# A change to a kernel

A Trainium2 kernel in Tile. Each change is traced through the code before it is run; then its result is given, and at the end why.

## The inputs

From the reference program:

~~~python
D_MODEL = 1024
BATCH = 1
SEQ = 1024
DEPTH = 1
DEC_BATCH = 8
DEC_SEQ = 16
PAST_LEN = 256
CHUNK = 64
D_MIX = D_MODEL
SSD_WIDTH = D_MIX // 2
SSD_HEAD_DIM = 64
SSD_HEADS = SSD_WIDTH // SSD_HEAD_DIM
SSD_GROUPS = 2
SSD_HPG = SSD_HEADS // SSD_GROUPS
D_STATE = 128
CONV_W = 4
CONV_DIM = SSD_WIDTH + 2 * SSD_GROUPS * D_STATE
SSD_CHUNK = CHUNK
CMLP_WIDTH = D_MIX - SSD_WIDTH
CMLP_GROUPS = 4
CMLP_GDIM = CMLP_WIDTH // CMLP_GROUPS
CMLP_CHUNK = 128
D_FF = 4 * D_MODEL
N_MOD = 6
IN_DIM = SSD_WIDTH + CONV_DIM + SSD_HEADS + 2 * CMLP_WIDTH
RMS_EPS = 1e-6
LN_EPS = 1e-5
kernel_name = 'hybrid_ssd_chunkmlp_stream_step'
_first_inputs = setup_inputs
_narrow_inputs = setup_inputs
~~~

The reference program's inputs, by name, type and shape:

~~~text
x_prompt: float32 [1, 1024, 1024]
x_sample: float32 [8, 16, 1024]
state_conv: float32 [1, 8, 3, 1024]
state_ssd: float32 [1, 8, 8, 64, 128]
c_prompt: float32 [1, 1024]
c_sample: float32 [8, 1024]
w_mod: float32 [1, 1024, 6144]
b_mod: float32 [1, 6144]
norm_g: float32 [1, 4, 1024]
w_in: float32 [1, 1024, 2568]
conv_w: float32 [1, 4, 1024]
conv_b: float32 [1, 1024]
dt_bias: float32 [1, 8]
a_log: float32 [1, 8]
d_skip: float32 [1, 8]
ssd_norm_g: float32 [1, 512]
v_ln_g: float32 [1, 512]
v_ln_b: float32 [1, 512]
w_s: float32 [1, 4, 128, 128]
b_s: float32 [1, 4, 128]
w_out: float32 [1, 1024, 1024]
w_ff1: float32 [1, 1024, 4096]
w_ff2: float32 [1, 4096, 1024]
~~~

## The kernel

This version passes the check below. Parts that the changes do not touch are left out, as marked.

~~~python
from collections import deque
import numpy as np
import concourse.bass as bass
import concourse.tile as tile
from concourse import mybir
from concourse._compat import with_exitstack
from contextlib import ExitStack
F32 = mybir.dt.float32
F32R = mybir.dt.float32r
BF16 = mybir.dt.bfloat16
AF = mybir.ActivationFunctionType
ALU = mybir.AluOpType
PSUM = bass.MemoryType.PSUM
DRAM = bass.MemoryType.DRAM
P = 128
D = 1024
KD = 8
NT = 9
GT = 3
GW = 384
# ... lines 21 to 27 stand in the diff
HT_SLOTS = {0: (0, 1), 1: (2, 3), 2: (1, 2)}
GA_SLOT = {0: 4, 1: 1, 2: 7}
YA_SLOT = {0: 8, 1: 4, 2: 3}
# ... lines 31 to 37 stand in the diff
    same = (k // 16) == (i // 16)
    c = np.zeros((P, C_N), np.float32)
    c[:, C_ID:C_ID + P] = k == i
    c[:, C_UP:C_UP + P] = k <= i
    c[:, C_US:C_US + P] = (k <= i) & same
    c[:, C_BLK:C_BLK + P] = -1.0 * same
    c[:, C_IND:C_IND + 8] = (k // 16) == np.arange(8)[None, :]
    c[:, C_SEL:C_SEL + 9] = (k % 32) == np.arange(9)[None, :]
# ... lines 46 to 49 left out
WAIT = dict(
# ... lines 51 to 59 left out
    prep2_stat=9600, prep2_stat0=0, prep2_stat1=4400, prep2_stat2=1200, rr=11700, rr0=800, rr1=13000, rr2=400,
# ... lines 61 to 64 left out
ENG = dict(p1hi=0, p2hi=0, ychi=0, yc=1, xdt=1, xw=1, xnD=1, L0=0, L1=0, sp=0, vg=0, vb=1, xr=1, S=0, rr=0, sz=1)
LO_POOL = {0, 1, 6, 7, 8, 9, 10, 11, 12, 13, 14, 15, 16, 17, 18, 19, 20, 21, 22, 24, 25, 26, 27, 28, 31, 32, 33, 35, 36, 39, 40, 41, 42, 43, 44, 46, 52, 53, 54, 55, 56, 60, 63, 64, 66, 68, 70, 72, 73, 77, 79, 80, 83, 85, 87, 89, 90, 91, 92, 93, 94, 95, 96, 97, 98, 100, 102, 103}
HI_FLIP = {2, 3, 4, 7, 10, 11, 12, 15, 16, 18, 19, 20, 21, 22, 25, 29, 33, 34, 35, 36, 38, 43, 45, 46, 54, 55, 56, 57, 59, 60, 62, 63, 67, 68, 70, 73, 75, 76, 77, 78, 80, 81, 82, 83, 84, 85, 87, 93, 94, 96, 99, 102, 103}
# ... lines 68 to 74 left out
class Task:
    def __init__(self, gen):
        self.gen = gen
        self.done = False
        self.ready = 0.0
    def step(self, now):
        if not self.done and now >= self.ready:
            try:
                self.ready = now + (next(self.gen) or 0.0)
            except StopIteration:
                self.done = True
class Lane:
    def __init__(self):
        self.q = deque()
    def add(self, gen):
        t = Task(gen)
        self.q.append(t)
        return t
    def step(self, now):
        while self.q and self.q[0].done:
# ... lines 95 to 98 left out
def tile_block(ctx, tc, io, out):
    nc = tc.nc
    pe, act, dve, pool, sync = nc.tensor, nc.scalar, nc.vector, nc.gpsimd, nc.sync
    load = sync.dma_start
    x_prompt, x_sample, x_t, c_t, vecs, w_s_t, cache_t = [
        io[n] for n in ("x_prompt", "x_sample", "x_t", "c_t", "vecs", "w_s_t", "cache_t")]
    w_mod, w_mod_a, w_xbc, w_u, w_a0, w_a, w_o, w_f1, w_ff2 = [
# ... lines 106 to 117 left out
    const = ctx.enter_context(tc.tile_pool(name="const", bufs=1))
    sp = ctx.enter_context(tc.tile_pool(name="sp", bufs=1))
    wp = ctx.enter_context(tc.tile_pool(name="wp", bufs=3))
    ps = ctx.enter_context(tc.tile_pool(name="ps", bufs=4, space=PSUM))
    dr = ctx.enter_context(tc.tile_pool(name="dr", bufs=1, space=DRAM))
    ta = ctx.enter_context(tc.tile_pool(name="ta", bufs=1))
    mix_stack = ExitStack()
    tp = mix_stack.enter_context(tc.tile_pool(name="tp", bufs=1))
    ctx.enter_context(tc.manual_schedule())
    def mmt(name):
        return ps.tile([P, 512], F32, tag="mm", name=name)
    def auxt(name):
        return ps.tile([P, 512], F32, tag="aux", name=name)
    def slot(s, shape, dtype, name):
        return sp.tile(shape, dtype, tag=f"S{s}", name=name)
    def fslot(s, shape, dtype, name):
        return sp.tile(shape, dtype, tag=f"F{s}", name=name)
    def tb(name):
        return ta.tile([P, 512], F32, tag="tb", name=name)
    def xt(name):
        return ta.tile([P, D], F32, tag="x", name=name, bufs=2)
    def gt(name):
        return ta.tile([P, 256], F32, tag="g", name=name, bufs=3)
    def sm1(name):
        return const.tile([P, 1], F32, tag="sm", name=name, bufs=20)
    laneA, laneB, laneC, laneD, laneE = [Lane() for _ in range(5)]
# ... lines 144 to 151 left out
    def run(main):
        for ns in main:
            tick(ns)
    def finish(*tasks):
        for t in tasks:
            while not t.done:
                tick(500.0)
    xs0 = [xt("x0"), xt("x1"), slot(0, [P, D], F32, "x2")]
    craw = fslot(1, [P, KD, 9], F32, "craw")
    cs = const.tile([P, C_N], F32, name="cs")
    colv = const.tile([P, 88], F32, name="colv")
    load(out=xs0[0], in_=xin(0))
    load(out=craw, in_=c_t)
    load(out=cs, in_=cst)
    for t in (1, 2):
        load(out=xs0[t], in_=xin(t))
# ... lines 168 to 171 left out
    nones = const.tile([P, P], F32, name="nones")
    pool.memset(nones, -1.0)
    mhalf = const.tile([P, 1], F32, name="mhalf")
    pool.memset(mhalf, -0.5)
    cT = const.tile([P, KD, 32], F32, name="cT")
    pool.memset(cT, 0.0)
    halo = const.tile([P, 8, 3], F32, name="halo")
    pool.memset(halo, 0.0)
    sil = fslot(2, [P, KD, 9], F32, "sil")
# ... lines 181 to 183 left out
    cwh = const.tile([P, 40], F32, name="cwh")
    b1 = const.tile([P, 8], F32, name="b1")
# ... lines 186 to 188 left out
    def split(hi, lo, src, on_act=False):
        if on_act:
            act.copy(hi, src)
        else:
            dve.tensor_copy(hi, src)
        dve.tensor_tensor(lo, src, hi.bitcast(F32), op=ALU.subtract)
# ... lines 195 to 199 left out
    def transpose4(src, name):
        pt = auxt(name)
        for k in range(4):
            pe.transpose(pt[:, P * k:P * k + P], src[:, P * k:P * k + P], ident)
        return pt
    def transpose_split(src, dst, off, name):
        v = transpose4(src, name).rearrange("p (k i) -> p k i", k=4)
        hi = dst[:, :, 0, off:off + P]
        act.copy(hi, v)
        dve.tensor_tensor(dst[:, :, 1, off:off + P], v, hi.bitcast(F32), op=ALU.subtract)
    def seq_xbc(c0=0):
        return [(w_xbc[c], 8, P) for c in range(c0, 8)]
    def seq_rest():
        return ([(w_a0[h], 4, 264) for h in range(2)] + [(w_a[0, h], 4, 256) for h in range(2)]
                + [(w_u[c], 8, P) for c in range(4)] + [(w_a[i, h], 4, 256) for i in (1, 2) for h in range(2)])
    def seq_out():
        return [(w_o[c, kp], 2, 512) for c in range(2) for kp in range(4)]
    wseq = seq_xbc(5) + seq_rest()
    for g in (1, 2):
# ... lines 219 to 233 stand in the diff
        if i < 15:
            return ("x", 5 + i) if i < 3 else ("r", i - 3)
        j = (i - 15) % 28
        if i >= 71:
            return ("o", i - 71)
        return ("x", j) if j < 8 else ("r", j - 8) if j < 20 else ("o", j - 20)
    keep_at = {}
    for i in range(n_mix):
        if i >= 7:
# ... lines 243 to 260 stand in the diff
            if i < len(wseq) - 1:
                hi, lo = [wp.tile([P, a, b], F32R, tag=n, name=f"w{n[0]}{i}") for n in ("hi", "lo")]
            else:
                hi, lo = [ta.tile([P, a, b], F32R, tag="x", name=f"w{n}x", bufs=2) for n in "hl"]
            raw = raws.pop(i)
            his[i] = (hi, lo)
            state["ns"] += 1
            if is_kept(i):
# ... lines 269 to 275 stand in the diff
            lows[i] = (lo, raw, hi)
            if i >= n_mix:
                w_low()
    def w_low(upto=10 ** 9):
# ... lines 280 to 286 stand in the diff
            d = dr.tile(list(t.shape), F32, name=f"kl{i}")
            load(out=d, in_=t.bitcast(F32))
            kept[key_of(i)] = d
    def w_next(ahead=2, lahead=3):
        i = state["nu"]
        state["nu"] += 1
        w_low()
        w_store()
        w_split(i + ahead)
        w_load(i + lahead)
        if keep_at.get(key_of(i)) == i:
            stores.append((i, his[i][1]))
        return his.pop(i)
    T_B = 3 * 163.0
    T_A = 3 * 110.0
    modT = {}
    for n in ("sh1", "G1", "sh2", "G2"):
        modT[n] = const.tile([P, KD, 9], F32, name=f"mod_{n}")
    gd = [dr.tile([9, D], F32, name=f"gd{i}") for i in range(2)]
# ... lines 306 to 308 left out
    def gate_for(i, t, gs):
        if t < 8:
            return gate[i]
        for s in range(8):
            load(out=gs[16 * s:16 * s + 16, :], in_=gd[i][1 + s].partition_broadcast(16))
        return gs
    def mod_task(rd, i, subs, scratch, pace):
        name, cj, c0, p0, col0, ng = (("sh2", 2, 72, 0, 2048, 1), ("G2", 0, 80, 64, 5120, 3))[i]
        rows, bb = scratch[:, 0:512], scratch[:, 512:1024]
        nk = len(subs) // 2
        def ld(k):
            for jj in range(2):
                load(out=subs[2 * (k % nk) + jj], in_=w_mod[P * k:P * k + P, 2048 * rd + D * jj:2048 * rd + D * jj + D])
        for k in range(nk):
            ld(k)
        for j in range(2):
            r = slice(p0 + 32 * j, p0 + 32 * j + 32)
            load(out=bb[r, :], in_=b_mod[col0 + 512 * j:col0 + 512 * j + 512].partition_broadcast(32))
        yield wait("mod_load", i)
        for k in range(KD):
            pm = auxt(f"pm{rd}{k}")
            for j in range(4):
                pe.matmul(pm[32 * j:32 * j + 32, :], cT[:, k, :],
                          subs[2 * (k % nk) + j // 2][:, 512 * (j % 2):512 * (j % 2) + 512],
                          start=True, stop=True, skip_group_check=True)
            if k + nk < KD:
# ... lines 335 to 341 left out
        for j in range(2):
            r = slice(p0 + 32 * j, p0 + 32 * j + 32)
            load(out=gg[r, :], in_=norm_g[ng, 512 * j:512 * j + 512].partition_broadcast(32))
# ... lines 345 to 347 left out
        if name == "G2":
# ... lines 349 to 351 left out
        q = slice(p0, p0 + 64)
# ... lines 353 to 355 left out
        for j in range(2):
            load(out=gd[i][:, 512 * j:512 * j + 512], in_=bb[p0 + 32 * j:p0 + 32 * j + 9, :])
    def gate_load(i):
        gate[i] = const.tile([P, D], F32, tag="gate", name=f"gate{i}")
        load(out=gate[i], in_=gd[i][0].partition_broadcast(P))
    def prep_stat(x, t, which):
        ss = sm1(f"ss{which}{t}")
        act.activation(tb(f"junk{which}{t}").bitcast(BF16), x, AF.Square, accum_out=ss)
        return rstd(ss, D, 1e-6, f"r{which}{t}")
    def modulate(h, src, t, which, half):
        G, sh = modT[f"G{which}"], modT[f"sh{which}"]
        if t < 8:
            for k in range(4):
                kk = 4 * half + k
                act.activation(h[:, k, :], src[:, k, :], AF.Identity, scale=G[:, kk, 0:1], bias=sh[:, kk, 0:1])
        else:
            v = src.rearrange("p k (s i) -> p k s i", s=8)
            h4 = h.rearrange("p k (s i) -> p k s i", s=8)
            gb = G[:, 4 * half:4 * half + 4, 1:9].unsqueeze(3).to_broadcast([P, 4, 8, 16])
            sb = sh[:, 4 * half:4 * half + 4, 1:9].unsqueeze(3).to_broadcast([P, 4, 8, 16])
            dve.tensor_tensor(h4, v, gb, op=ALU.mult)
            dve.tensor_tensor(h4, h4, sb, op=ALU.add)
    def prep_half(x, t, dst, off, half):
        pt = transpose4(x[:, 512 * half:512 * half + 512], f"pt2{t}{half}")
# ... lines 380 to 386 stand in the diff
        while GT * g not in x1ok:
            yield
        r = prep_stat(xs[0], GT * g, 2)
        yield wait("prep2_stat", g)
        dve.tensor_scalar_mul(xs[0], xs[0], r)
        yield wait("prep2_norm", g)
        for tl in range(GT):
            t = GT * g + tl
            yield from prep_half(xs[tl], t, dst, P * tl, 0)
            if tl + 1 < GT:
                while t + 1 not in x1ok:
                    yield
                r = prep_stat(xs[tl + 1], t + 1, 2)
            yield wait("prep2_next", g)
            yield from prep_half(xs[tl], t, dst, P * tl, 1)
            if tl + 1 < GT:
                dve.tensor_scalar_mul(xs[tl + 1], xs[tl + 1], r)
            if tl == 0:
                xs[2] = get(2)
            yield wait("prep2_next", g)
    hT, gA, up, sz, dtx, yT = {}, {}, {}, {}, {}, {}
    def new_hT(g):
        hT[g] = [slot(s, [P, 4, 2, GW], F32R, f"hT{g}{i}") for i, s in enumerate(HT_SLOTS[g])]
    def new_gA(g):
        gA[g] = slot(GA_SLOT[g], [P, 8, GW], F32, f"gA{g}")
    def prep1_task(g, after):
        def nat(tl):
            x = xt(f"x{GT * g + tl}")
            load(out=x, in_=xin(GT * g + tl))
            return x
        def tr(tl):
            x = xt(f"xT{GT * g + tl}").rearrange("p (k i) -> p k i", k=KD)
            load(out=x, in_=x_t[GT * g + tl])
# ... lines 420 to 429 left out
        for tl in range(GT):
            t = GT * g + tl
            pr = auxt(f"pr{t}")
            pe.matmul(pr[:, 0:P], rs[tl].to_broadcast([P, P]), ident, start=True, stop=True)
            dve.tensor_tensor(h, h, pr[:, 0:P].unsqueeze(1).to_broadcast([P, KD, P]), op=ALU.mult)
            yield wait("prep1_norm", g)
            for half in range(2):
                hh = h[:, 4 * half:4 * half + 4, :]
                modulate(hh, hh, t, 1, half)
            yield wait("prep1_split", g)
            if tl == 0:
                while not after.done:
                    yield
                new_hT(g)
            for half in range(2):
                o = slice(P * tl, P * tl + P)
                split(hT[g][half][:, :, 0, o], hT[g][half][:, :, 1, o], h[:, 4 * half:4 * half + 4, :], ENG["p1hi"])
            h = nh
            if tl == 0:
                nh = tr(2)
            yield wait("prep1_next", g)
# ... lines 451 to 465 stand in the diff
        for dst, src in ((dtb, dt_bias), (acol, a_log), (dsk, d_skip), (gss, ssd_norm_g), (vg, v_ln_g), (vb, v_ln_b),
                         (brow, b_s)):
            load(out=dst, in_=src.partition_broadcast(P))
        yield wait("set_load")
        act.activation(acol, acol, AF.Exp)
        dve.tensor_scalar_mul(acol, acol, -1.0)
        yield wait("set_pw")
        for i, U in ((0, U_p), (1, U_s)):
            dve.scalar_tensor_tensor(wsT[:, i], wsT[:, i], 0.5, U.unsqueeze(1).to_broadcast([P, 4, P]),
                                     op0=ALU.mult, op1=ALU.mult)
        yield wait("set_pcc")
        dve.tensor_scalar_mul(brow, brow, 0.5)
    late = deque()
    def flush():
        late.extend(nxt)
        nxt.clear()
        while late:
            late.popleft()()
    def gelu2(dst, src, n, name, then=None):
        a = (gt(name) if n <= 256 else tp.tile([P, 412], F32, tag="cv", name=name, bufs=3))[:, 0:n]
        act.activation(a, src, AF.Square)
        dve.scalar_tensor_tensor(a, a, 1.0 / GELU_A, src, op0=ALU.add, op1=ALU.mult)
        def second():
            act.activation(a, a, AF.Tanh, scale=GELU_S * GELU_A)
            dve.scalar_tensor_tensor(dst, a, 1.0, src, op0=ALU.add, op1=ALU.mult)
            if then is not None:
                then()
        late.append(second)
    def m_proj_a(g, n, name, evac):
        accs = [None] * GT
        for half in range(2):
            wh, wl = w_next()
            for tl in range(GT):
                if half == 0:
                    accs[tl] = mmt(f"{name}_{tl}")
                xs = hT[g][half][:, :, :, P * tl:P * tl + P]
                o = accs[tl][:, 0:n]
                for k in range(4):
                    first, last = half == 0 and k == 0, half == 1 and k == 3
                    pe.matmul(o, xs[:, k, 0], wh[:, k, :], start=first, stop=False)
                    pe.matmul(o, xs[:, k, 0], wl[:, k, :], start=False, stop=False)
                    pe.matmul(o, xs[:, k, 1], wh[:, k, :], start=False, stop=last)
                flush()
                if half == 1:
# ... lines 510 to 513 left out
    def mm3_b(out, wh, wl, xh, xl, first, last):
        pe.matmul(out, wh, xh, start=first, stop=False)
        pe.matmul(out, wh, xl, start=False, stop=False)
        pe.matmul(out, wl, xh, start=False, stop=last)
    def m_proj_b(g, name, evac):
        pb = mmt(name)
        wh, wl = w_next()
        for k in range(KD):
            xs = hT[g][k // 4]
            mm3_b(pb[:, 0:GW], wh[:, k, :], wl[:, k, :], xs[:, k % 4, 0, :], xs[:, k % 4, 1, :], k == 0, k == KD - 1)
# ... lines 524 to 530 left out
    def xbc_evac(g, ct, pb, bufs=None):
        if bufs is None:
            pre = tp.tile([P, 412], F32, tag="cv", name=f"pre{g}_{ct}", bufs=3)
            acc = tp.tile([P, 412], F32, tag="cv", name=f"cva{g}_{ct}", bufs=3)
        else:
            pre, acc = bufs
# ... lines 537 to 579 left out
        eng("vg").tensor_tensor(vt, vt, vg, op=ALU.mult)
        eng("vb").tensor_tensor(vt, vt, vb, op=ALU.add)
# ... lines 582 to 606 left out
            def f(tl, a):
                if half == 0:
                    dve.tensor_tensor(dtx[g][:, tl, :], a[:, 0:8], dtb, op=ALU.add)
                a = a[:, 8:264] if half == 0 else a[:, 0:256]
                th = gt(f"zt{g}{tl}{half}")
                act.activation(th, a, AF.Tanh, scale=0.5)
                dve.scalar_tensor_tensor(sz[g][:, tl, 256 * half:256 * half + 256], th, 1.0, a, op0=ALU.add, op1=ALU.mult)
                zdone[g] = tl + GT * half
# ... lines 615 to 646 left out
    def ssd_gates(g, d):
        x = dtx[g].rearrange("p t h -> p (t h)")
        def sm(n):
            return const.tile([P, 24], F32, tag="s24", name=f"{n}{g}", bufs=12)
# ... lines 651 to 707 left out
        rr = slot(RR_SLOT[g], [P, GT, 8, P], F32R, f"rr{g}")
        hm = cs[:, C_HM:C_HM + 24].rearrange("p (t h) -> p t h", t=GT)
        for tl in range(GT):
            eng("rr").tensor_tensor(rr[:, tl], hl.bitcast(F32).unsqueeze(1).to_broadcast([P, 8, P]),
                                    hm[:, tl, :].unsqueeze(2).to_broadcast([P, 8, P]), op=ALU.mult)
# ... lines 713 to 729 left out
        dve.scalar_tensor_tensor(xn, xn, r, gss, op0=ALU.mult, op1=ALU.mult)
        yield wait("yT", g)
        transpose_split(xn, yT[g][0], P * tl, f"yT{t}")
    def ssd_tile(g, tl, d):
        t = GT * g + tl
        smp = t == 8
        off = P * tl
        A = gA[g]
# ... lines 738 to 789 left out
                eng("S").tensor_tensor(v8(S), v8(S), bch(d["eal"], tl), op=ALU.mult)
# ... lines 791 to 847 left out
    def ssd_task(g):
# ... lines 849 to 854 left out
        yield wait("rr", g)
        for tl in range(GT):
# ... lines 857 to 862 left out
    x1d = [dr.tile([P, D], F32, name=f"x1d{t}") for t in range(NT)]
    M = {}
    def m_out(g):
        M[g] = slot(M_SLOT[g], [P, GT, D], F32, f"M{g}")
# ... lines 867 to 869 left out
        for c in range(2):
            accs = [None] * GT
            for kp in range(4):
                wh, wl = w_next()
                for tl in range(GT):
                    if kp == 0:
                        accs[tl] = mmt(f"wo{g}{c}{tl}")
                    o = accs[tl]
                    for k in range(2):
                        kk = 2 * kp + k
                        xs = yT[g][kk // 4][:, kk % 4, :, P * tl:P * tl + P]
                        pe.matmul(o, xs[:, 0], wh[:, k, :], start=(kk == 0), stop=False)
                        pe.matmul(o, xs[:, 0], wl[:, k, :], start=False, stop=False)
                        pe.matmul(o, xs[:, 1], wh[:, k, :], start=False, stop=(kk == 7))
                    if kp == 3:
                        act.copy(M[g][:, tl, 512 * c:512 * c + 512], o)
                        act.activation(tb(f"mj{g}{tl}{c}"), o, AF.Square, accum_out=sst[tl][c])
# ... lines 887 to 891 left out
    def out_task(g, sst, ready):
        def get(tl):
            x = xt(f"xr{GT * g + tl}")
            load(out=x, in_=xin(GT * g + tl))
            return x
        def stats(tl):
            pool.tensor_tensor(sst[tl][0], sst[tl][0], sst[tl][1], op=ALU.add)
            return rstd(sst[tl][0], D, 1e-6, f"mr{GT * g + tl}")
        while not ready:
            yield
        xs = [get(0), get(1), None]
        r = stats(0)
        yield wait("xr", g)
        for tl in range(GT):
            t = GT * g + tl
            gv = gate_for(0, t, xt("gs1")) if t == 8 else gate[0]
            if t == 8:
                yield wait("gs1")
            m = M[g][:, tl, :]
            dve.scalar_tensor_tensor(m, m, r, gv, op0=ALU.mult, op1=ALU.mult)
            eng("xr").tensor_tensor(m, m, xs[tl], op=ALU.add)
            if tl + 1 < GT:
                while tl + 1 not in ready:
                    yield
                r = stats(tl + 1)
            yield wait("x1", g)
            load(out=x1d[t], in_=m)
            x1ok.add(t)
            if tl == 0:
                xs[2] = get(2)
    h2, x1ok = {}, set()
# ... lines 923 to 933 stand in the diff
    def start_up():
        xT = slot(4, [P, KD, GW], F32, "xT")
        for tl in range(GT):
            x = xs0[tl]
            ss = sm1(f"ss1{tl}")
            act.activation(gt(f"junk1{tl}").bitcast(BF16), x[:, 0:512], AF.Square, accum_out=ss)
            ssb = sm1(f"ssb1{tl}")
            act.activation(gt(f"junkb1{tl}").bitcast(BF16), x[:, 512:D], AF.Square, accum_out=ssb)
            dve.tensor_tensor(ss, ss, ssb, op=ALU.add)
            r = rstd(ss, D, 1e-6, f"r1{tl}")
            dve.tensor_scalar_mul(x, x, r)
        NA = 6
        accs = [mmt(f"xs{i}") if i < 4 else auxt(f"xs{i}") for i in range(NA)]
        W = {}
        wms, pms = {}, {}
        def mms(kt, ct):
            wh, wl = W[ct]
            xs = hT[0][kt // 4]
            mm3_b(accs[ct][:, 0:GW], wh[:, kt, :], wl[:, kt, :], xs[:, kt % 4, 0, :], xs[:, kt % 4, 1, :],
                  kt == 0, kt == KD - 1)
        def ld_f(kt):
            for half in range(2):
                n = (2 * kt + half) % 5
                if kt < 2:
                    wm = wp.tile([P, 4, 2, P], F32, tag=("hi", "lo")[half], name=f"wma{kt}{half}")
                elif n < 3:
                    wm = fslot(n, [P, 4, 2, P], F32, f"wma{kt}{half}")
                else:
                    wm = xt(f"wma{kt}{half}").rearrange("p (k a c) -> p k a c", k=4, a=2)
                load(out=wm, in_=w_mod_a[kt, half])
                wms[kt, half] = wm
        raw5 = {}
        raw3 = slot(8, [P, 3, KD, P], F32, "wx")
        pieces = []
        for sl in (2, 3, 5, 7):
            blk = slot(sl, [P, 3, KD, P], F32R, f"ws{sl}")
            pieces += [blk[:, i] for i in range(3)]
        def ld_w(ct):
            if ct < 5:
                src = w_xbc[ct]
                if ct < 3:
                    raw5[ct] = raw3[:, ct]
                else:
                    raw5[ct] = wp.tile([P, KD, P], F32, tag="raw", name=f"wx{ct}", bufs=2)
                load(out=raw5[ct], in_=src)
            else:
                w_load(0)
        def split_hi(ct):
            if ct < 5:
                W[ct] = pieces[2 * ct:2 * ct + 2]
                act.copy(W[ct][0], raw5[ct])
            else:
                W[ct] = w_next(0)
        def split_lo(ct):
            if ct < 5:
                dve.tensor_tensor(W[ct][1], raw5[ct], W[ct][0].bitcast(F32), op=ALU.subtract)
# ... lines 990 to 1025 left out
        todo = []
        nw = 0
        loads = LOADS
        pos = 0
        def issue(upto):
            nonlocal pos
            while pos < min(upto, len(loads)):
                kind, i = loads[pos]
# ... lines 1034 to 1042 left out
        done = set()
        for kt in range(KD + 1):
            if kt < KD:
# ... lines 1046 to 1048 left out
            new = kt < KD and nw < nw_at[kt]
            if new:
                split_hi(nw)
            avail = [(k, c) for k in range(kt) for c in range(nw) if (k, c) not in done]
# ... lines 1053 to 1057 left out
            if kt < KD:
# ... lines 1059 to 1064 left out
            done.update(avail)
        assert len(done) == KD * NA and nw == NA
        w_split(2)
# ... lines 1068 to 1071 left out
    def evac_first(accs):
        blk = [slot(2, [P, 7, 412], F32, "cv2"), slot(3, [P, 5, 412], F32, "cv3")]
        bufs = [blk[0][:, i] for i in range(7)] + [blk[1][:, i] for i in range(5)]
        todo = [xbc_evac(0, ct, a, (bufs[2 * ct], bufs[2 * ct + 1])) for ct, a in enumerate(accs)]
        def task():
            for f in todo:
# ... lines 1078 to 1083 left out
    r7 = slot(7, [P, 3, D], F32, "modB7")
    r8 = slot(8, [P, 3, D], F32, "modB8")
    mod_tasks[0] = laneC.add(mod_task(1, 0, [r7[:, 0], r7[:, 1], r7[:, 2], r8[:, 0]], r8[:, 2], wait("modB")))
    laneB.add(prep1_task(1, evac))
    run(m_in(0, 6))
    r0 = slot(0, [P, 3, D], F32, "modC0")
    mod_tasks[1] = laneC.add(mod_task(2, 1, [r0[:, 0], r0[:, 1]], r0[:, 2], wait("modC")))
    gate_load(0)
    run(m_in(1))
    p1 = laneB.add(prep1_task(2, ssd_tasks[1]))
    finish(ssd_tasks[0], *gm_tasks[0])
    run(m_out(0))
    finish(ssd_tasks[1], p1)
    run(m_in(2))
    flags["in2"] = True
    load(out=conv_t, in_=keep)
    finish(*gm_tasks[1])
# ... lines 1101 to 1127 stand in the diff
        pos = [auxt(f"po{rnd}{t}{c}") for c in range(2)]
        order = [(d, c) for d in range(KB) for c in range(2)]
        if rnd == NR - 1 and t == NT - 1:
# ... lines 1131 to 1137 stand in the diff
            pe.matmul(pos[c], xs[:, 1], wh[:, 0, cc], start=False, stop=(d == KB - 1))
        for c in range(2):
            cc = slice(512 * c, 512 * c + 512)
            if rnd == 0:
                dve.tensor_copy(a[:, cc], pos[c])
            else:
                dve.tensor_tensor(a[:, cc], a[:, cc], pos[c], op=ALU.add)
        yield 12 * 216.0
    def fin_a(t, halves):
        a = acc[t // GT][:, t % GT, :]
        junk = tb(f"fj{t}")
        n = 2 if halves else 1
        w = D // n
        sss = []
        for c in range(n):
            ss = sm1(f"fss{t}{c}")
            act.activation(junk.bitcast(BF16)[:, 0:w], a[:, w * c:w * c + w], AF.Square, accum_out=ss)
            sss.append(ss)
        return sss
    def fin_r(t, sss):
        if len(sss) == 2:
            dve.tensor_tensor(sss[0], sss[0], sss[1], op=ALU.add)
        return rstd(sss[0], D, 1e-6, f"fr{t}")
    def fin_mul(t, r, cuts=((0, 512), (512, D))):
        a = acc[t // GT][:, t % GT, :]
        gv = gs2["s"] if t == 8 else gate[1]
        for lo, hi in cuts:
            cc = slice(lo, hi)
            dve.scalar_tensor_tensor(a[:, cc], a[:, cc], r, gv[:, cc], op0=ALU.mult, op1=ALU.mult)
    def fin_add(t, x1, cuts):
        a = acc[t // GT][:, t % GT, :]
        for lo, hi, e in cuts:
# ... lines 1170 to 1237 stand in the diff
def laid_out(inp):
    a = {n: inp[n] if n[0] == 'x' else inp[n][0] for n in _SAME}
    x = np.concatenate([inp['x_prompt'][0], inp['x_sample'].reshape(P, D)])
    a['x_t'] = x.reshape(NT, P, KD, P).transpose(0, 3, 2, 1)
    a['c_t'] = np.concatenate([inp['c_prompt'], inp['c_sample']]).reshape(9, KD, P).transpose(2, 1, 0)
    b_mod, norm_g = inp['b_mod'][0], inp['norm_g'][0]
    a['vecs'] = np.concatenate([v.reshape(-1, P) for v in (
        inp['conv_w'][0], inp['conv_b'][0], norm_g[0], norm_g[2], b_mod[0:2048], b_mod[3072:5120])]).T
    ws = inp['w_s'][0]
    a['w_s_t'] = np.stack([ws, np.tile(ws[:, :16, :16], (1, 8, 8))]).transpose(3, 0, 1, 2)
    a['cache_t'] = inp['state_conv'][0].reshape(24, KD, P).transpose(2, 1, 0)
    a['h0_t'] = inp['state_ssd'][0].reshape(8, 512, P).transpose(0, 2, 1)
    a['w_mod_a'] = inp['w_mod'][0][:, :2 * D].reshape(2, 4, P, 2, KD, P).transpose(4, 0, 2, 1, 3, 5)
    def tiles_b(w):
        return w.reshape(KD, P, -1, P).transpose(2, 1, 0, 3)
# ... lines 1253 to 1260 left out
    a['w_f1'] = tiles_b(inp['w_ff1'][0])
    a['cst'] = shape_constants()
    return {n: np.ascontiguousarray(v) for n, v in a.items()}
def kernel(**inputs):
    import concourse.bacc as bacc
    from concourse.bass_utils import run_bass_kernel_spmd
    nc = bacc.Bacc("TRN2", target_bir_lowering=False, num_devices=1)
    arrays, io = {}, {}
    for name, a in laid_out(inputs).items():
        arrays[f"in_{name}_dram"] = a
        io[name] = nc.dram_tensor(f"in_{name}_dram", a.shape, mybir.dt.from_np(a.dtype), kind="ExternalInput").ap()
    out = [nc.dram_tensor(f"out_{i}_dram", s, F32, kind="ExternalOutput").ap() for i, s in enumerate(_OUTS)]
# ... lines 1273 to 1276 left out
    conv = conv.transpose(2, 1, 0).reshape(27, D)
    return (y_p, y_s, np.ascontiguousarray(conv[24:27]).reshape(1, 1, 3, D),
            np.ascontiguousarray(ssd_p.T).reshape(1, 1, 8, 64, P),
            np.ascontiguousarray(conv[0:24]).reshape(1, 8, 3, D),
            np.ascontiguousarray(ssd_s.transpose(0, 2, 1)).reshape(1, 8, 8, 64, P), v_s)
~~~

## The check

Each version is built for the chip and then run in the instruction-level simulator with its race detector on. The run must end, and the outputs must be finite and agree with the reference within bounds. A version can fail by a data race, a semaphore race, a deadlock, NaN or inf, wrong values, a read of memory that it has not written, or a refusal by the build. The simulator fills memory that was never written with NaN and refuses most reads of bytes that still belong to an earlier tile. Tile gives a tile its slot at its first write; tiles of one tag take their slots in the order in which the code first writes them, while other ready work may be reordered; a deadlock over slots is found when the kernel is built.

## Change 1, to the kernel above

~~~diff
--- before.py
+++ after.py
@@ -21,7 +21,7 @@
 DFF = 4096
 KB = 2
 NR = DFF // (KB * P)
-NF = 2
+NG = 3
 GELU_A = 0.044715
 GELU_S = 0.7978845608028654
 C_ID, C_UP, C_US, C_BLK, C_IND, C_SEL, C_HM, C_PAR, C_N = 0, 128, 256, 384, 512, 520, 529, 553, 555
@@ -31,7 +31,7 @@
 YB_SLOT = {0: 7, 1: 0, 2: 8}
 RR_SLOT = {0: 5, 1: 5, 2: 5}
 M_SLOT = {0: 3, 1: 1, 2: 7}
-H2_SLOTS = {0: (0, 4), 1: (5, 2), 2: (3, 8)}
+H2_SLOTS = {0: (0, 4), 1: (None, 2), 2: (5, 1)}
 def shape_constants():
     k = np.arange(P)[:, None]
     i = np.arange(P)[None, :]
@@ -219,15 +219,10 @@
         wseq += seq_xbc() + seq_rest() + seq_out()
     wseq += seq_out()
     n_mix = len(wseq)
-    def seq_ff1(rnd):
-        return [(w_f1[c], 8, P) for c in range(KB * rnd, KB * rnd + KB)]
     def seq_ff2(rnd):
         return [(w_ff2[P * c:P * c + P, :].unsqueeze(1), 1, D) for c in range(KB * rnd, KB * rnd + KB)]
-    for f in (seq_ff1, seq_ff2):
-        for rnd in range(NF):
-            wseq += f(rnd)
     for rnd in range(NR):
-        wseq += seq_ff1(rnd) + seq_ff2(rnd)
+        wseq += seq_ff2(rnd)
     def key_of(i):
         if i >= n_mix:
             return None
@@ -243,18 +238,18 @@
             keep_at.setdefault(key_of(i), i)
     kept, stores = {}, []
     raws, his, lows = {}, {}, {}
-    state = dict(nl=0, ns=0, nu=0)
+    state = dict(nl=0, ns=0, nu=0, cap=n_mix)
     def is_kept(i):
         return key_of(i) is not None and keep_at[key_of(i)] < i if i >= 7 else False
     def w_load(upto):
-        while state["nl"] < min(upto + 1, len(wseq)):
+        while state["nl"] < min(upto + 1, state["cap"]):
             i = state["nl"]
             src, a, b = wseq[i]
             raws[i] = wp.tile([P, a, b], F32, tag="raw", name=f"wr{i}", bufs=2)
             load(out=raws[i], in_=src)
             state["nl"] += 1
     def w_split(upto):
-        while state["ns"] < min(upto + 1, len(wseq)):
+        while state["ns"] < min(upto + 1, state["cap"]):
             i = state["ns"]
             w_load(i)
             _, a, b = wseq[i]
@@ -269,7 +264,7 @@
                 load(out=lo.bitcast(F32), in_=kept[key_of(i)])
                 act.copy(hi, raw)
                 continue
-            if (i < n_mix) == (i in HI_FLIP):
+            if i < n_mix and i in HI_FLIP:
                 dve.tensor_copy(hi, raw)
             else:
                 act.copy(hi, raw)
@@ -280,7 +275,7 @@
         for i in sorted(lows):
             if i <= upto:
                 lo, raw, hi = lows.pop(i)
-                (pool if i in LO_POOL else dve).tensor_tensor(lo, raw, hi.bitcast(F32), op=ALU.subtract)
+                (pool if i < n_mix and i in LO_POOL else dve).tensor_tensor(lo, raw, hi.bitcast(F32), op=ALU.subtract)
     def w_store():
         while stores:
             i, t = stores.pop(0)
@@ -380,7 +375,8 @@
         h = x[:, 512 * half:512 * half + 512].rearrange("p (k i) -> p k i", k=4)
         modulate(h, pt.rearrange("p (k i) -> p k i", k=4), t, 2, half)
         yield wait("prep2_split", t // GT) if t < 8 else 300.0
-        split(dst[half][:, :, 0, off:off + P], dst[half][:, :, 1, off:off + P], h, ENG["p2hi"])
+        if dst[half] is not None:
+            split(dst[half][:, :, 0, off:off + P], dst[half][:, :, 1, off:off + P], h, ENG["p2hi"])
     def prep_group(g, dst, get):
         xs = [get(0), get(1), None]
         yield wait("prep2_load", g)
@@ -451,15 +447,15 @@
     dtb = const.tile([P, 8], F32, name="dtb")
     acol = const.tile([P, 8], F32, name="acol")
     dsk = const.tile([P, 8], F32, name="dsk")
-    gss = const.tile([P, 512], F32, name="gss")
-    vg = const.tile([P, 512], F32, name="vg")
-    vb = const.tile([P, 512], F32, name="vb")
-    wsT = const.tile([P, 2, 4, P], F32, name="wsT")
-    cache = const.tile([P, 8, 24], F32, name="cache")
+    gss = tp.tile([P, 512], F32, name="gss")
+    vg = tp.tile([P, 512], F32, name="vg")
+    vb = tp.tile([P, 512], F32, name="vb")
+    wsT = tp.tile([P, 2, 4, P], F32, name="wsT")
+    cache = tp.tile([P, 8, 24], F32, name="cache")
     keep = const.tile([P, 8, 27], F32, name="keep")
-    S = const.tile([P, 512], F32, name="S")
-    eals = const.tile([P, 8, 8], F32, name="eals")
-    brow = const.tile([P, 4, P], F32, name="brow")
+    S = tp.tile([P, 512], F32, name="S")
+    eals = tp.tile([P, 8, 8], F32, name="eals")
+    brow = tp.tile([P, 4, P], F32, name="brow")
     def setup_task():
         load(out=wsT, in_=w_s_t)
         load(out=cache, in_=cache_t)
@@ -923,11 +919,11 @@
     def prep2_task(g, keep_m, after=()):
         while not all(t.done for t in after):
             yield
-        h2[g] = [slot(s, [P, 4, 2, GW], F32R, f"h2T{g}{i}") for i, s in enumerate(H2_SLOTS[g])]
+        h2[g] = [s if s is None else slot(s, [P, 4, 2, GW], F32R, f"h2T{g}{i}") for i, s in enumerate(H2_SLOTS[g])]
         def get(tl):
             if keep_m:
                 return M[g][:, tl, :]
-            x = acc[0][:, tl, :]
+            x = A0[:, tl, :]
             load(out=x, in_=x1d[GT * g + tl])
             return x
         yield from prep_group(g, h2[g], get)
@@ -1101,27 +1097,197 @@
     run(m_out(1))
     finish(ssd_tasks[2], *gm_tasks[2])
     mix_stack.close()
-    fp = ctx.enter_context(tc.tile_pool(name="fp", bufs=1))
-    acc = [fp.tile([P, GT, D], F32, name="acc0"), None, None]
+    f1_stack = ExitStack()
+    fp = f1_stack.enter_context(tc.tile_pool(name="fp", bufs=1))
+    A0 = slot(5, [P, GT, D], F32, "A0")
     p2 = laneC.add(prep2_task(0, False))
-    p3 = laneE.add(prep2_task(1, True))
+    p3 = laneE.add(prep2_task(1, True, (p2,)))
+    tt = {}
+    TV = {}
+    def t_task(early):
+        while not (p2.done and p3.done):
+            yield
+        if early:
+            t1 = [fslot(i, [P, 2, 2, GW], F32R, f"T1{i}") for i in range(2)]
+            t2 = [fslot(2, [P, 2, 2, GW], F32R, "T20"), fp.tile([P, 2, 2, GW], F32R, tag="t2", name="T21")]
+            for n, pair in ((1, t1), (2, t2)):
+                TV[n] = [pair[k // 2][:, k % 2] for k in range(4)]
+            todo = ((1, t1), (2, t2))
+        else:
+            t3, t4 = slot(3, [P, 4, 2, GW], F32R, "T3"), slot(8, [P, 4, 2, GW], F32R, "T4")
+            for n, t in ((3, t3), (4, t4)):
+                TV[n] = [t[:, k] for k in range(4)]
+            todo = ((3, [t3]), (4, [t4]))
+        for tl in range(GT):
+            w = A0[:, tl, :].rearrange("p (k i) -> p k i", k=KD)
+            v = M[1][:, tl, :].rearrange("p (k i) -> p k i", k=KD)
+            b11, b21, b12, b22 = w[:, 0:4], w[:, 4:8], v[:, 0:4], v[:, 4:8]
+            if early:
+                dve.tensor_tensor(b22, b22, b12, op=ALU.subtract)
+                dve.tensor_tensor(b12, b12, b11, op=ALU.subtract)
+                dve.tensor_tensor(b11, b11, b22, op=ALU.add)
+                dve.tensor_tensor(b21, b21, b11, op=ALU.subtract)
+                yield 2000.0
+            src = {1: b12, 2: b11, 3: b22, 4: b21}
+            o = slice(P * tl, P * tl + P)
+            for n, ts in todo:
+                m = 4 // len(ts)
+                for j, t in enumerate(ts):
+                    split(t[:, :, 0, o], t[:, :, 1, o], src[n][:, m * j:m * j + m], True)
+                yield 1500.0
+    tt[0] = laneE.add(t_task(True))
     run(m_out(2))
-    finish(p2)
-    p4 = laneC.add(prep2_task(2, True))
+    finish(tt[0])
+    tt[1] = laneE.add(t_task(False))
+    p4 = laneC.add(prep2_task(2, True, (tt[1],)))
+    fd = [[dr.tile([P, 4, GW], F32, name=f"fd{q}{g}") for g in range(GT)] for q in range(DFF // 512)]
+    units = [(p, False, True) for p in range(NG)] + [(p, True, False) for p in range(NG)]
+    units += [(p, True, True) for p in range(NG, DFF // 256)]
+    FULL = ("A11", "S2", "S1", "S3", "A12", "A22", "S4", "A21")
+    jobs, raw1, sums, ops = [], {}, {}, {}
+    for u, (p, plain, fast) in enumerate(units):
+        names = FULL if plain and fast else FULL[:7] if fast else ("A11", "A12", "A22", "A21")
+        jobs += [(u, n) for n in names]
+    pos = dict(job=0, raw=0)
+    def f1_raw(u):
+        while pos["raw"] <= min(u, len(units) - 1):
+            v = pos["raw"]
+            for c in range(2):
+                raw1[v, c] = fp.tile([P, KD, P], F32, tag="raw1", name=f"wf{v}{c}", bufs=4)
+                load(out=raw1[v, c], in_=w_f1[2 * units[v][0] + c])
+            pos["raw"] += 1
+    def f1_prep(upto):
+        while pos["job"] < min(upto, len(jobs)):
+            u, n = jobs[pos["job"]]
+            f1_raw(u)
+            ra, rb = raw1[u, 0], raw1[u, 1]
+            a = dict(A11=ra[:, 0:4], A12=ra[:, 4:8], A21=rb[:, 0:4], A22=rb[:, 4:8])
+            def total(name, x, y, op):
+                sums[name] = fp.tile([P, 4, P], F32, tag="s", name=f"{name}_{u}", bufs=4)
+                dve.tensor_tensor(sums[name], x, y, op=op)
+            if n == "S2":
+                total("S1", a["A21"], a["A22"], ALU.add)
+                total("S2", sums["S1"], a["A11"], ALU.subtract)
+            elif n == "S3":
+                total("S3", a["A11"], a["A21"], ALU.subtract)
+            elif n == "S4":
+                total("S4", a["A12"], sums["S2"], ALU.subtract)
+            src = a[n] if n[0] == "A" else sums[n]
+            t = wp.tile([P, 2, 4, P], F32R, tag=("hi", "lo")[pos["job"] % 2], name=f"op{u}{n}")
+            split(t[:, 0], t[:, 1], src, True)
+            ops[u, n] = t
+            pos["job"] += 1
+            if n == jobs[-1][1] or pos["job"] < len(jobs) and jobs[pos["job"]][0] != u:
+                f1_raw(u + 2)
+    def ev(name):
+        return fp.tile([P, GW], F32, tag="ev", name=name, bufs=2)
+    def ev_raw(name):
+        return wp.tile([P, GW], F32, tag="raw", name=name, bufs=2)
+    def prod(bank, op, xs, first, last):
+        for k in range(4):
+            x = xs[k]
+            pe.matmul(bank, op[:, 0, k, :], x[:, 0], start=first and k == 0, stop=False, skip_group_check=True)
+            pe.matmul(bank, op[:, 0, k, :], x[:, 1], start=False, stop=False, skip_group_check=True)
+            pe.matmul(bank, op[:, 1, k, :], x[:, 0], start=False, stop=last and k == 3, skip_group_check=True)
+    def f_out(c, g, src, q=None):
+        q = src if q is None else q
+        act.activation(q, src, AF.Relu)
+        act.activation(q, q, AF.Square)
+        load(out=fd[c // 4][g][:, c % 4, :], in_=q)
+    def m_f1():
+        B11 = [h2[0][0][:, k] for k in range(4)]
+        B21 = [h2[0][1][:, k] for k in range(4)]
+        B22 = [h2[1][1][:, k] for k in range(4)]
+        at = 0
+        for u, (p, plain, fast) in enumerate(units):
+            a, b = 2 * p, 2 * p + 1
+            if plain and 2 not in G2:
+                finish(p4)
+                G2[2] = [[h2[2][i][:, k] for k in range(4)] for i in range(2)]
+            n_here = sum(1 for j in jobs if j[0] == u)
+            def take(n):
+                nonlocal at
+                at += 1
+                f1_prep(at + 5)
+                return ops[u, n]
+            if not fast:
+                W1 = auxt(f"W1{u}")[:, 0:GW]
+                prod(W1, take("A11"), G2[2][0], True, False)
+                yield 12 * 175.0
+                prod(W1, take("A12"), G2[2][1], False, True)
+                f_out(a, 2, W1, ev_raw(f"qa{u}"))
+                yield 12 * 175.0
+                W2 = auxt(f"W2{u}")[:, 0:GW]
+                prod(W2, take("A22"), G2[2][1], True, False)
+                yield 12 * 175.0
+                prod(W2, take("A21"), G2[2][0], False, True)
+                f_out(b, 2, W2, ev(f"qb{u}"))
+                yield 12 * 175.0
+                continue
+            X, Y, Z = [mmt(f"{n}{u}")[:, 0:GW] for n in "XYZ"]
+            o = take("A11")
+            prod(X, o, B11, True, True)
+            pu = ta.tile([P, 2, GW], F32, tag="x", name=f"pu{u}", bufs=2)
+            p1, u2 = pu[:, 0], pu[:, 1]
+            act.copy(p1, X)
+            if plain:
+                W1 = auxt(f"W1{u}")[:, 0:GW]
+                prod(W1, o, G2[2][0], True, False)
+            yield 12 * 175.0
+            prod(Y, take("S2"), TV[2], True, True)
+            dve.tensor_tensor(u2, p1, Y, op=ALU.add)
+            yield 12 * 175.0
+            prod(Z, take("S1"), TV[1], True, True)
+            yield 12 * 175.0
+            o = take("S3")
+            if u == 0:
+                finish(tt[1])
+            prod(Y, o, TV[3], False, True)
+            u3 = ev_raw(f"u3_{u}")
+            dve.tensor_tensor(u3, p1, Y, op=ALU.add)
+            dve.tensor_tensor(u3, u3, Z, op=ALU.add)
+            f_out(b, 1, u3)
+            yield 12 * 175.0
+            o = take("A12")
+            prod(X, o, B21, False, True)
+            f_out(a, 0, X, ev(f"q0{u}"))
+            if plain:
+                prod(W1, o, G2[2][1], False, True)
+                f_out(a, 2, W1, ev_raw(f"qa{u}"))
+            yield 12 * 175.0
+            o = take("A22")
+            prod(Y, o, TV[4], False, True)
+            dve.tensor_tensor(p1, p1, Y, op=ALU.add)
+            f_out(b, 0, p1)
+            if plain:
+                W2 = auxt(f"W2{u}")[:, 0:GW]
+                prod(W2, o, G2[2][1], True, False)
+            yield 12 * 175.0
+            prod(Z, take("S4"), B22, False, True)
+            dve.tensor_tensor(u2, u2, Z, op=ALU.add)
+            f_out(a, 1, u2)
+            yield 12 * 175.0
+            if plain:
+                prod(W2, take("A21"), G2[2][0], False, True)
+                f_out(b, 2, W2, ev(f"qb{u}"))
+                yield 12 * 175.0
+    G2 = {}
+    run(m_f1())
+    f1_stack.close()
+    state["cap"] = len(wseq)
+    acc = [slot(5, [P, GT, D], F32, "acc0"), slot(1, [P, GT, D], F32, "acc1"), None]
+    fq = ctx.enter_context(tc.tile_pool(name="fq", bufs=1))
+    acc[2] = fq.tile([P, GT, D], F32, name="acc2")
     gs2 = {}
-    def ff1(rnd, d, w, g, f):
-        wh, wl = w
-        pf = mmt(f"ff{rnd}{d}{g}")[:, 0:GW]
-        for k in range(KD):
-            xs = h2[g][k // 4]
-            mm3_b(pf, wh[:, k, :], wl[:, k, :], xs[:, k % 4, 0, :], xs[:, k % 4, 1, :], k == 0, k == KD - 1)
-            if k == 3:
-                yield 4 * T_B
-        q = fp.tile([P, GW], F32, tag="q", name=f"q{rnd}{d}{g}", bufs=3)
-        act.activation(q, pf, AF.Relu)
-        act.activation(q, q, AF.Square)
-        split(f[:, d, 0, :], f[:, d, 1, :], q)
-        yield 4 * T_B
+    F_SLOTS = ((7, 0, 3), (4, 8, 2))
+    fv, fraw = {}, {}
+    def f_load(q, g):
+        fraw[q, g] = fslot(g, [P, 4, GW], F32, f"fr{q}{g}")
+        load(out=fraw[q, g], in_=fd[q][g])
+    def f_split(q, g):
+        fv[q, g] = slot(F_SLOTS[q % 2][g], [P, 4, 2, GW], F32R, f"f{q}{g}")
+        r = fraw.pop((q, g))
+        split(fv[q, g][:, :, 0, :], fv[q, g][:, :, 1, :], r, True)
     def ff2(rnd, t, w2, f):
         g, tl = t // GT, t % GT
         a = acc[g][:, tl, :]
@@ -1131,7 +1297,7 @@
             order = [(d, c) for c in range(2) for d in range(KB)]
         for d, c in order:
             wh, wl = w2[d]
-            xs = f[:, d, :, P * tl:P * tl + P]
+            xs = f[:, KB * (rnd % 2) + d, :, P * tl:P * tl + P]
             cc = slice(512 * c, 512 * c + 512)
             pe.matmul(pos[c], xs[:, 0], wh[:, 0, cc], start=(d == 0), stop=False)
             pe.matmul(pos[c], xs[:, 0], wl[:, 0, cc], start=False, stop=False)
@@ -1170,68 +1336,49 @@
             cc = slice(lo, hi)
             e.tensor_tensor(x1[:, cc], x1[:, cc], a[:, cc], op=ALU.add)
             load(out=yout(t)[:, cc], in_=x1[:, cc])
-    def ff_first():
-        f = [fslot(r, [P, KB, 2, GW], F32R, f"f{r}_0") for r in range(NF)]
-        for r in range(NF):
-            for d in range(KB):
-                yield from ff1(r, d, w_next(2, 3), 0, f[r])
-        for r in range(NF):
+    def m_f2():
+        nq = DFF // 512
+        gate_load(1)
+        for g in range(GT):
+            f_load(0, g)
+        w_split(state["nu"] + 1)
+        for g in range(GT):
+            f_split(0, g)
+        xall = []
+        pend = None
+        for rnd in range(NR):
+            q, r = rnd // 2, rnd % 2
             w2 = [w_next(2, 2), w_next(1, 2)]
-            for tl in range(GT):
-                yield from ff2(r, tl, w2, f[r])
-    def ff_round(rnd, groups):
-        f = {g: fslot(g, [P, KB, 2, GW], F32R, f"f{rnd}_{g}") for g in groups}
-        for d in range(KB):
-            w = w_next(1 + d, 3)
-            for g in groups:
-                if rnd == 0 and d == 0 and g == 2:
-                    finish(p4)
-                yield from ff1(rnd, d, w, g, f[g])
-        if rnd == 0:
-            acc[2] = slot(7, [P, GT, D], F32, "acc2")
-            gate_load(1)
-        w2 = [w_next(2, 2), w_next(1, 2)]
-        for t in [GT * g + tl for g in groups for tl in range(GT)]:
-            yield from ff2(rnd, t, w2, f[t // GT])
-    def ff_last():
-        rnd = NR - 1
-        xall = [slot(i, [P, GT, D], F32, f"x1f{i}") for i in (0, 4, 5)]
-        f = [fslot(g, [P, KB, 2, GW], F32R, f"f{rnd}_{g}") for g in range(3)]
-        w1 = [w_next(1, 3), w_next(1, 2)]
-        for t in range(NT):
-            load(out=xall[t // GT][:, t % GT, :], in_=x1d[t])
-        gs2["s"] = gate_for(1, 8, slot(2, [P, D], F32, "gs2"))
-        w2 = []
-        pend = None
-        for kind, i in ((1, 0), (1, 1), (1, 2), (1, 3), (2, 0), (2, 1), (2, 2), (2, 3), (1, 4), (2, 4), (1, 5),
-                        (2, 5), (2, 6), (2, 7), (2, 8)):
-            if kind == 1:
-                yield from ff1(rnd, i % KB, w1[i % KB], i // KB, f[i // KB])
-                if i == KB - 1:
-                    w2 = [w_next(0, 0), w_next(0, 0)]
-                continue
-            yield from ff2(rnd, i, w2, f[i // GT])
-            part = fin_a(i, i == 8)
-            if pend is not None and i == 8:
-                fin_mul(*pend)
-            r = fin_r(i, part)
-            if pend is not None:
-                if i < 8:
+            last = rnd == NR - 1
+            if r == 0 and q + 1 < nq:
+                for g in range(GT):
+                    f_load(q + 1, g)
+            if rnd == NR - 2:
+                gs2["s"] = gate_for(1, 8, fslot(0, [P, D], F32, "gs2"))
+            if last:
+                xall = [slot(i, [P, GT, D], F32, f"x1f{i}") for i in F_SLOTS[(q + 1) % 2]]
+                for t in range(NT):
+                    load(out=xall[t // GT][:, t % GT, :], in_=x1d[t])
+            for t in range(NT):
+                yield from ff2(rnd, t, w2, fv[q, t // GT])
+                if r == 0 and t % GT == 1 and q + 1 < nq:
+                    f_split(q + 1, t // GT)
+                if not last:
+                    continue
+                part = fin_a(t, t == 8)
+                if pend is not None and t == 8:
                     fin_mul(*pend)
-                fin_add(pend[0], xall[pend[0] // GT][:, pend[0] % GT, :],
-                        ((0, 896, pool), (896, D, dve)) if i < 8 else ((0, 512, dve), (512, D, dve)))
-            pend = (i, r)
+                rr = fin_r(t, part)
+                if pend is not None:
+                    if t < 8:
+                        fin_mul(*pend)
+                    fin_add(pend[0], xall[pend[0] // GT][:, pend[0] % GT, :],
+                            ((0, 896, pool), (896, D, dve)) if t < 8 else ((0, 512, dve), (512, D, dve)))
+                pend = (t, rr)
         for lo, hi, e in ((0, 384, pool), (384, D, dve)):
             fin_mul(8, pend[1], ((lo, hi),))
             fin_add(8, xall[2][:, 2, :], ((lo, hi, e),))
-    def m_ff():
-        yield from ff_first()
-        finish(p3)
-        acc[1] = slot(1, [P, GT, D], F32, "acc1")
-        for rnd in range(NR - 1):
-            yield from ff_round(rnd, (1, 2) if rnd < NF else (0, 1, 2))
-        yield from ff_last()
-    run(m_ff())
+    run(m_f2())
 _SAME = ['x_prompt', 'x_sample', 'w_mod', 'b_mod', 'norm_g', 'dt_bias', 'a_log', 'd_skip', 'ssd_norm_g', 'v_ln_g',
          'v_ln_b', 'b_s', 'w_ff2']
 _OUTS = [(1, 1024, 1024), (8, 16, 1024), (P, KD, 27), (P, 512), (8, P, 512), (1, 8, 16, 512)]
~~~

### Trace

**Step 1. Inventory.**
- Constants: `NF` goes, `NG = 3` arrives; `H2_SLOTS` becomes 1:(None,2), 2:(5,1).
- `wseq` loses every ff1 tile; `state["cap"]` stops loads at `n_mix`.
- `HI_FLIP` and `LO_POOL` now apply only for `i < n_mix`.
- `prep_half` skips the split for a None destination.
- Eight setup tiles move from `const` to `tp`.
- `prep2_task` loads group 0 into `A0` (tag S5).
- New: `t_task` (F0–F2, `t2`, S3, S8), `f1_raw`/`f1_prep`, `m_f1` (mm, aux, `x`, `raw`, `ev`, `s`, `raw1`), DRAM tiles `fd`.
- `ff2` indexes `KB * (rnd % 2) + d`; `m_f2` replaces `ff_first`, `ff_round` and `ff_last`.

**Step 2. Is the algebra right?** `t_task` forms b22=B22−B12, b12=B12−B11, b11=B11+B22−B12, b21=B21−b11. These are Winograd's T3, T1, T2 and −T4. Sums: S1=A21+A22, S2=S1−A11, S3=A11−A21, S4=A12−S2.
- X = A11·B11, then + A12·B21, giving C11 → `f_out(a, 0, ...)`.
- Y = S2·T2, then + S3·T3; u3 = p1+Y+Z with Z = S1·T1, giving C22 → `f_out(b, 1, u3)`.
- Y then gains A22·(−T4); p1+Y = C21 → `(b, 0)`.
- Z gains S4·B22; u2+Z = C12 → `(a, 1)`.

Signs and destinations agree. W1 and W2 are the plain halves for group 2.

**Step 3. PSUM accumulation after an intermediate read.** X is started once by `start=first and k == 0`, copied by ACT, then extended with `first=False`. The Trainium skill's PSUM page states that a matmul without `first_mm` adds where the bit is set, and that a synchronised mid-group read is allowed. X, Y, Z, W1 and W2 are separate `[P, 512]` F32 tiles, each a full 2 KiB bank, so no other start clears their bits. Each DVE op has one PSUM input; Pool gets none.

**Step 4. Are B values still whole when T is formed?** `prep_half` modulates in place, so `A0` and `M[1]` hold fp32 h transposed, half 0 in columns 0:512, matching `w[:, 0:4]`. B12 is never split, and `h2[1][0]` is never indexed. `t_task` waits on `p2.done and p3.done`, so h2[0] and h2[1][1] are split first. The late pass uses b22 and b21, which the early pass leaves final. Shapes: t1[j] slice [P,2,128], source m=2; T3 slice [P,4,128], m=4. Equal.

**Step 5. Slots.** Each S tile is 12288 B, both as 4·2·384·4 and as 3·1024·4. Before p2, S0 and S4 held yT[1], read by `m_out(1)`; S5 held rr[2], then `misc`, both finished with `ssd_tasks[2]`. S2 held hT[2][1], done in `m_in(2)`, then `h0`, done with `ssd_tasks[2]`. T3/T4 take S3/S8, which held yT[2]; `tt[1]` is added after `run(m_out(2))`. h2[2] takes S5 and S1 only after `tt[1]`, when A0 and M[1] are consumed. M[2] stays in S7 until p4 ends. No tile is read after its slot is handed on.

**Step 6. Operand rotation.** Jobs alternate hi/lo, three buffers each: six tiles. At `at=1`, `f1_prep(6)` makes jobs 0..5; at `at=2`, job 6 takes job 0's slot, and job 0's products (X, W1) were already issued. In a full unit W1 uses A12 before `take("A22")`, and W2 uses A22 before `take("S4")`. Final trips clamp at `len(jobs)`. `raw1`: unit 0, then `f1_raw(2)` loads 1 and 2; unit 2 takes unit 0's buffers after its last job (S4, or A21). `s`: S1..S4, four buffers; S2 is read last by S4, before the next unit's S1 exists.

**Step 7. Tag `x`.** `pu` uses two `x` buffers, also used by `out_task(2)` for xr and gs1. If pu0 were written while both `x` buffers still had a later reader, ACT would wait on the first of these readers; with DVE's `u2` add ahead of that reader's DVE scale, a cycle. Can they interleave? `m_f1` starts only after `finish(tt[0])`, which follows p2, p3 in sequence, then three trips of 2000+1500+1500 ns. `m_out(2)` has 8·3·6 matmuls of 512 columns, about 31 µs at 216 ns. p2 starts at its beginning, p3 follows with a 4400 ns stat wait, and T adds 15 µs, so `tt[0]` likely ends well after `out_task(2)`. Several waits and the lane of `out_task` are left out; this is a residual risk, not a shown fault.

**Step 8. Other lane waits.** p4 is awaited by `finish(p4)` before the first plain unit, u=3. `finish(tt[1])` sits before TV[3] is used; T1/T2 come from `tt[0]`. `prep2` transposes use aux and consume it before yielding, so W1/W2 do not starve it.

**Step 9. `fd` coverage.** Chunks a=2p, b=2p+1 for p=0..15 write c//4 = 0..7 and c%4. Groups 0 and 1 come from fast units, group 2 from the three plain units 3..5 and from units 6..18. Each part is stored before `f_load`.

**Step 10. `m_f2`.** q=0 splits into S7, S0, S3; q=1 into S4, S8, S2; acc takes S5, S1 and fq. `f_split(q + 1, ...)` in r=0 overwrites f(q−1), last read one round earlier. Weights: `w_next(2,2)` holds i..i+2 in three buffers; at the next round i+4 reuses i+1, already consumed. `w_low()` runs at once for `i >= n_mix`. Last: rnd 14 puts gs2 in F0, free as f(7) was split in rnd 12; rnd 15 puts xall in S7, S0, S3, where f(6) ended at rnd 13. f(7) is in S4, S8, S2.

**Step 11. Space.** fp: 6144+16384+8192+3072 = 33792 B. The old fp was 12288+4608 = 16896, and const shrinks by 8192+4096+768+256+2048 = 15360. Growth is 1536 B in that phase; the mix phase is unchanged. The full total cannot be formed, and the growth is small. The moved tiles have users only in mix tasks, all finished before `mix_stack.close()`.

**Step 12. Weighing.** The algebra, rotations and slot lifetimes close. The riskiest new access is `pu` on tag `x`, held back by `finish(tt[0])`, although part of that timing is unseen. The forecast is a pass, with deadlock as the main alternative.

Verdict before the run: it passes the check (chance of passing: 75 in 100).

### Result

The version passed the check. It also gave the right result on a Trainium2 chip.

## Why change 1 passed

A near version read memory that it had not written, or went out of bounds:

~~~text
RuntimeError: Attempt to read data for sbuf tensor T3_5504 (id: 714) accessed memory that's potentially conflicting with
  - yTa2_3902 (line 132, id: 501)
~~~

From that version to this one:

~~~diff
--- before.py
+++ after.py
@@ -1240,5 +1240,8 @@
             prod(Z, take("S1"), TV[1], True, True)
             yield 12 * 175.0
-            prod(Y, take("S3"), TV[3], False, True)
+            o = take("S3")
+            if u == 0:
+                finish(tt[1])
+            prod(Y, o, TV[3], False, True)
             u3 = ev_raw(f"u3_{u}")
             dve.tensor_tensor(u3, p1, Y, op=ALU.add)
~~~

The easiest place to break is the first read of `TV[3]`. `t_task(False)` fills T3 in three 128-column trips with a yield after each split, while `prod(Y, o, TV[3], False, True)` reads all 384 columns. T3 is `slot(3, ...)`, and `YA_SLOT` gives group 2 the same slot, so columns not yet rewritten are still yTa2's, the tile that the message names.

By nominal pacing T3's last split comes two trips of 3000 ns in, at 6000 ns, and the read after three yields of 2100 ns, at 6300 ns. That margin is thin, and how the lanes advance (`tick`) is not printed. Without the added lines the read could be written into the program ahead of its write, which gives it nothing to wait for.

The near version shows this: a read of T3_5504 met bytes "potentially conflicting" with yTa2_3902. The message does not name the reading instruction, but apart from the splits' own reads of what they have just written only `prod` reads T3, and the two versions differ only in the wait before it in unit 0. In the passing version `if u == 0: finish(tt[1])` runs every T3 and T4 split first, so `TV[4]` is covered too. T1 and T2 are covered by `finish(tt[0])`. The rule, that most reads of bytes still owned by an earlier tile are refused, comes from the stated check and the message.

The trace in hindsight. The forecast was right. Step 8 decided it: "`finish(tt[1])` sits before TV[3] is used". Step 12 nevertheless ranked `pu` as the riskiest access; the near run failed at the T3 read.

False statements:
- Step 5, "Each S tile is 12288 B": x2 in S0 is 4096 B, cv2 is 11536 B.
- Step 6, "job 0's products (X, W1)": unit 0 has `plain` False, so only X.

The result settles step 7's doubt over tag `x` for this build, and step 11's unformed space total. Step 7 and step 11's claim about the moved tiles' users rested partly on left-out lines.

To carry over. When a paced side task fills a tile in pieces and the main sequence reads it whole, check that the main sequence finishes that task before its first read, especially where the tile reuses another tile's slot.
